# A change to a kernel

A Trainium2 kernel in Tile. Each change is traced through the code before it is run; then its result is given, and at the end why.

## The inputs

From the reference program:

~~~python
D_MODEL = 2048
BATCH = 1
SEQ = 256
DEPTH = 1
CHUNK = 64
EPS = 1e-6
A_WIDTH = D_MODEL
A_GROUPS = 8
A_GROUP_W = A_WIDTH // A_GROUPS
A_BLOCK = 128
B_HEAD_DIM = 128
B_HEADS = D_MODEL // B_HEAD_DIM
KV_LATENT = D_MODEL // 4
IDX_HEADS = D_MODEL // 128
IDX_DIM = 64
TOPK_MAX = 256
Q_BLOCK = 128
D_FF = ((8 * D_MODEL + 3 * 256 - 1) // (3 * 256)) * 256
SPLIT_SIZES = (2 * A_WIDTH, B_HEADS * B_HEAD_DIM, KV_LATENT, IDX_HEADS * IDX_DIM, IDX_DIM, IDX_HEADS, 2 * D_MODEL)
N_IN = 2 * A_WIDTH + B_HEADS * B_HEAD_DIM + KV_LATENT + IDX_HEADS * IDX_DIM + IDX_DIM + IDX_HEADS + 2 * D_MODEL
kernel_name = "hybrid_gmlp_dsa_block"
_first_inputs = setup_inputs
_narrow_inputs = setup_inputs
~~~

The reference program's inputs, by name, type and shape:

~~~text
x: float32 [1, 256, 2048]
norm1_g: float32 [1, 2048]
w_in: float32 [1, 2048, 11856]
a_ln_g: float32 [1, 2048]
a_ln_b: float32 [1, 2048]
a_w_s: float32 [1, 8, 128, 128]
a_b_s: float32 [1, 8, 128]
kv_norm_g: float32 [1, 512]
w_uk: float32 [1, 512, 16, 128]
w_uv: float32 [1, 512, 16, 128]
w_oa: float32 [1, 2048, 2048]
w_ob: float32 [1, 2048, 2048]
w_out: float32 [1, 2048, 2048]
norm2_g: float32 [1, 2048]
w_ff_gate: float32 [1, 2048, 5632]
w_ff_up: float32 [1, 2048, 5632]
w_ff_down: float32 [1, 5632, 2048]
final_g: float32 [2048]
~~~

## The kernel

This version passes the check below.

~~~python
from contextlib import ExitStack
import concourse.bass as bass
import concourse.tile as tile
from concourse import mybir
from concourse.masks import make_identity
from concourse._compat import with_exitstack
F32 = mybir.dt.float32
F32R = mybir.dt.float32r
BF16 = mybir.dt.bfloat16
I32 = mybir.dt.int32
AF = mybir.ActivationFunctionType
ALU = mybir.AluOpType
AX = mybir.AxisListType
P = 128
T = 256
D = 2048
KT = D // P
CHUNK = 64
EPS = 1e-6
HEADS = 16
LAT = 512
IDXH = 16
IDXD = 64
TOPK = 64
GROUPS = 8
FF = 5632
NFB = FF // 512
KVW = LAT + IDXD + IDXH
NEG = -1.0e38
MARK = -3.0e38
WARM = 8
@with_exitstack
def block_kernel(ctx: ExitStack, tc: tile.TileContext, a, out):
    nc = tc.nc
    const = ctx.enter_context(tc.tile_pool(name="const", bufs=1))
    wp = ctx.enter_context(tc.tile_pool(name="wp", bufs=4))
    tp = ctx.enter_context(tc.tile_pool(name="tp", bufs=24))
    np_ = ctx.enter_context(tc.tile_pool(name="np", bufs=11))
    sp = ctx.enter_context(tc.tile_pool(name="sp", bufs=1))
    acc_p = ctx.enter_context(tc.tile_pool(name="acc", bufs=4, space=bass.MemoryType.PSUM))
    aux_p = ctx.enter_context(tc.tile_pool(name="aux", bufs=4, space=bass.MemoryType.PSUM))
    def t_tile(name, dt=F32R):
        return tp.tile([P, 4, T], dt, tag="T", name=name)
    def n_tile(name):
        return np_.tile([P, 2, 512], F32, tag="N", name=name)
    def acc_tile(name):
        return acc_p.tile([P, 512], F32, tag="acc", name=name)
    def aux_tile(name):
        return aux_p.tile([P, 512], F32, tag="aux", name=name)
    def split(h, l, src, scale=None):
        hf = h.bitcast(F32)
        if scale is None:
            nc.scalar.activation(h, src, AF.Copy)
            nc.vector.tensor_tensor(l, src, hf, op=ALU.subtract)
        else:
            nc.scalar.activation(h, src, AF.Copy, scale=scale)
            nc.vector.scalar_tensor_tensor(l, src, scale, hf, op0=ALU.mult, op1=ALU.subtract)
    def wchunk(src, cols, keep=False):
        raw = wp.tile([P, 1024], F32, tag="raw", name="raw")
        if keep:
            h, l = (t_tile(z).rearrange("p a b -> p (a b)") for z in ("kept_h", "kept_l"))
        else:
            h = wp.tile([P, 1024], F32R, tag="wh", name="wh")
            l = wp.tile([P, 1024], F32R, tag="wl", name="wl")
        nc.sync.dma_start(raw[:, :cols], src)
        split(h[:, :cols], l[:, :cols], raw[:, :cols])
        return h, l
    def mm3(o, lh, ll, rh, rl, start, stop, **kw):
        nc.tensor.matmul(o, lh, rh, start=start, stop=False, **kw)
        nc.tensor.matmul(o, lh, rl, start=False, stop=False, **kw)
        nc.tensor.matmul(o, ll, rh, start=False, stop=stop, **kw)
    def nat_group(w, ks, x, name):
        acc = [acc_tile(f"{name}_{t}") for t in range(2)]
        for c in range(len(ks) // 2):
            wh, wl = wchunk(w[c], 1024)
            for j in range(2):
                i = 2 * c + j
                xh, xl = x(ks[i])
                for t in range(2):
                    s = slice(t * P, (t + 1) * P)
                    mm3(acc[t], xh[:, s], xl[:, s], wh[:, j * 512:(j + 1) * 512],
                        wl[:, j * 512:(j + 1) * 512], i == 0, i == len(ks) - 1)
        return acc
    def tr_group(w, ks, x, name, bank=acc_tile, beside=None):
        acc = [bank(f"{name}_{b}").rearrange("p (c t) -> p c t", c=2) for b in range(2)]
        for c in range(len(ks) // 2):
            wh, wl = wchunk(w[c], 1024)
            for j in range(2):
                i = 2 * c + j
                xh, xl = x(ks[i])
                for ct in range(4):
                    s = slice(j * 512 + ct * P, j * 512 + (ct + 1) * P)
                    o = acc[ct // 2][:, ct % 2, :]
                    last = i == len(ks) - 1
                    nc.tensor.matmul(o, wh[:, s], xh, start=(i == 0 and ct % 2 == 0), stop=False,
                                     skip_group_check=True)
                    nc.tensor.matmul(o, wh[:, s], xl, start=False, stop=False, skip_group_check=True)
                    nc.tensor.matmul(o, wl[:, s], xh, start=False, stop=last, skip_group_check=True)
            if beside is not None:
                beside(c)
        return acc
    def rsqrt(dst, src, mul, add, m, name):
        v = sp.tile([P, m], F32, tag=f"rs_v{m}", name=f"{name}_v", bufs=2)
        y = sp.tile([P, m], F32, tag=f"rs_y{m}", name=f"{name}_y", bufs=2)
        w = sp.tile([P, m], F32, tag=f"rs_w{m}", name=f"{name}_w", bufs=2)
        nc.vector.tensor_scalar(v, src, mul, add, op0=ALU.mult, op1=ALU.add)
        nc.vector.tensor_scalar(y.bitcast(I32), v.bitcast(I32), -0.5, 1597463007.0,
                                op0=ALU.mult, op1=ALU.add)
        for three in (3.0, 12.0, 768.0):
            if m == 1:
                nc.vector.scalar_tensor_tensor(w, y, y, v, op0=ALU.mult, op1=ALU.mult)
            else:
                nc.vector.tensor_tensor(w, y, y, op=ALU.mult)
                nc.vector.tensor_tensor(w, w, v, op=ALU.mult)
            nc.vector.scalar_tensor_tensor(y, w, three, y, op0=ALU.subtract, op1=ALU.mult)
        nc.vector.tensor_scalar(dst, y, -1.0 / 8192.0, None, op0=ALU.mult)
    def transposed(src, name, h, l, scale=None):
        for b in range(2):
            pt = aux_tile(f"{name}_pt{b}").rearrange("p (c t) -> p c t", c=2)
            for c in range(2):
                for t in range(2):
                    ct = 2 * b + c
                    nc.tensor.transpose(pt[:, c, t * P:(t + 1) * P], src[:, t, ct * P:(ct + 1) * P], ident)
            if scale is None:
                split(h[:, 2 * b:2 * b + 2], l[:, 2 * b:2 * b + 2], pt)
            else:
                for c in range(2):
                    ct = 2 * b + c
                    split(h[:, ct], l[:, ct], pt[:, c], scale=scale[:, ct:ct + 1])
    warm = const.tile([P, 512], BF16, name="warm")
    nc.vector.memset(warm, 0.0)
    table = const.tile([P, 1], BF16, name="table")
    nc.scalar.activation(table, warm[:, :1], AF.Copy)
    wps = aux_tile("warm_ps")
    for _ in range(WARM):
        nc.tensor.matmul(wps, warm[:, :P], warm, start=True, stop=True)
    xh_t = [t_tile(f"xh{i}") for i in range(4)]
    xl_t = [t_tile(f"xl{i}") for i in range(4)]
    xr_t = [n_tile(f"xr{i}").rearrange("p a b -> p (a b)").rearrange("p (k t) -> p k t", t=T) for i in range(4)]
    cols = const.tile([P, 44], F32, name="cols")
    g1, g2, gkv, bs = cols[:, 0:16], cols[:, 16:32], cols[:, 32:36], cols[:, 36:44]
    def x_load(k, n):
        nc.sync.dma_start(xr_t[k // 4][:, k % 4:k % 4 + n], a["xT"][:, k:k + n, :])
    def x_split(k):
        i, j = k // 4, k % 4
        split(xh_t[i][:, j], xl_t[i][:, j], xr_t[i][:, j], scale=g1[:, k:k + 1])
    def x_of(k):
        return xh_t[k // 4][:, k % 4], xl_t[k // 4][:, k % 4]
    ident = const.tile([P, P], F32, name="ident")
    make_identity(nc, ident)
    kd_h = sp.tile([P, 2, T], F32R, name="kd_h")
    kd_l = sp.tile([P, 2, T], F32R, name="kd_l")
    nc.gpsimd.memset(kd_h.bitcast(F32), 0.0)
    nc.gpsimd.memset(kd_l.bitcast(F32), 0.0)
    x_nat = a["x"].rearrange("(t p) (n c) -> n p t c", p=P, c=512)
    def sumsq(ss, src, n):
        for t in range(2):
            junk = sp.tile([P, 512], BF16, tag="junk", name="junk")
            nc.scalar.activation(junk, src[:, t], AF.Square, accum_out=ss[:, n, t:t + 1])
    def row_rstd(ss, name):
        s2 = sp.tile([P, 2], F32, name=f"{name}_s2")
        nc.vector.tensor_reduce(s2, ss.rearrange("p n t -> p t n"), axis=AX.X, op=ALU.add)
        r = const.tile([P, 2], F32, name=f"{name}_r")
        rsqrt(r, s2, 1.0 / D, EPS, 2, name)
        return r
    ss1 = sp.tile([P, 4, 2], F32, name="ss1")
    KS = list(range(KT))
    HW = KVW // 2
    kv = [[acc_tile(f"kv{b}{t}") for t in range(2)] for b in range(2)]
    for k in range(KT):
        wh, wl = wchunk(a["w_kv"][k], KVW)
        if k < 2 or k % 2 == 0:
            x_load(k, 1 if k < 2 else 2)
        if k == 0:
            nc.sync.dma_start(cols, a["cols"])
        x_split(k)
        xh, xl = x_of(k)
        for b in range(2):
            for t in range(2):
                s = slice(t * P, (t + 1) * P)
                mm3(kv[b][t][:, :HW], xh[:, s], xl[:, s], wh[:, b * HW:(b + 1) * HW],
                    wl[:, b * HW:(b + 1) * HW], k == 0, k == KT - 1)
    qi = []
    def index_queries(g, bank, beside=None):
        acc = tr_group(a["w_qi"][g], KS, x_of, f"qi{g}", bank, beside)
        h, l = t_tile(f"qih{g}"), t_tile(f"qil{g}")
        for b in range(2):
            split(h[:, 2 * b:2 * b + 2], l[:, 2 * b:2 * b + 2], acc[b])
        qi.append((h, l))
    def x_sums(c):
        if 0 < c < 5:
            xn = n_tile(f"xn{c}")
            nc.sync.dma_start(xn, x_nat[c - 1])
            sumsq(ss1, xn, c - 1)
    index_queries(0, aux_tile, x_sums)
    r1 = row_rstd(ss1, "r1")
    c_n = n_tile("c_n")
    kk = sp.tile([P, 2, 2, IDXD], F32, name="kk")
    wi = sp.tile([P, 2, IDXH], F32, name="wi")
    ssk = sp.tile([P, 2], F32, name="ssk")
    rk = sp.tile([P, 2], F32, name="rk")
    o1 = LAT - HW
    for t in range(2):
        r = r1[:, t:t + 1]
        nc.scalar.activation(c_n[:, t, :HW], kv[0][t][:, :HW], AF.Copy, scale=r)
        nc.scalar.activation(c_n[:, t, HW:], kv[1][t][:, :o1], AF.Copy, scale=r)
        for j in range(2):
            nc.vector.tensor_scalar(kk[:, t, j], kv[1][t][:, o1:o1 + IDXD], r, None, op0=ALU.mult)
        nc.vector.tensor_scalar(wi[:, t], kv[1][t][:, o1 + IDXD:HW], r, r, op0=ALU.mult, op1=ALU.mult)
        junk = sp.tile([P, 512], BF16, tag="junk", name="junk")
        nc.scalar.activation(junk, c_n[:, t], AF.Square, accum_out=ssk[:, t:t + 1])
    pk = aux_tile("pk")
    for t in range(2):
        nc.tensor.transpose(pk[:, t * P:(t + 1) * P], kk[:, t].rearrange("p a b -> p (a b)"), ident)
    for j in range(2):
        s = slice(64 * j, 64 * j + 64)
        split(kd_h[s, j], kd_l[s, j], pk[s, :T])
    rsqrt(rk, ssk, 1.0 / LAT, EPS, 2, "rk")
    for t in range(2):
        nc.vector.tensor_scalar(c_n[:, t], c_n[:, t], rk[:, t:t + 1], None, op0=ALU.mult)
    def c_of(k):
        return cT_h[:, k], cT_l[:, k]
    index_queries(1, acc_tile)
    cT_h, cT_l = t_tile("cT_h"), t_tile("cT_l")
    transposed(c_n, "cT", cT_h, cT_l, scale=gkv)
    score = [sp.tile([P, w], F32, name=f"score{i}") for i, w in enumerate((P, T))]
    def score_pair(hp):
        qh, ql = (z[:, hp % 4] for z in qi[hp // 4])
        for t in range(2):
            w = (t + 1) * P
            ps = aux_tile("lg").rearrange("p (a s) -> p a s", a=2)[:, :, :w]
            s = slice(t * P, (t + 1) * P)
            mm3(ps, qh[:, s], ql[:, s], kd_h[:, :, :w], kd_l[:, :, :w], True, True)
            rl = sp.tile([P, 2, T], F32, tag="z", name="rl", bufs=2)
            nc.scalar.activation(rl[:, :, :w], ps, AF.Relu, scale=(IDXD * IDXH) ** -0.5)
            for j in range(2):
                c = 2 * hp + j
                if c == 0:
                    nc.vector.tensor_scalar(score[t], rl[:, j, :w], wi[:, t, c:c + 1], None, op0=ALU.mult)
                else:
                    nc.vector.scalar_tensor_tensor(score[t], rl[:, j, :w], wi[:, t, c:c + 1], score[t],
                                                   op0=ALU.mult, op1=ALU.add)
    for hp in range(8):
        score_pair(hp)
    keep = sp.tile([P, T + P], F32, name="keep")
    for t in (1, 0):
        w = (t + 1) * P
        nc.vector.memset(score[t][0:CHUNK, w - CHUNK:w], NEG)
        for i in range(TOPK // 8):
            m8 = sp.tile([P, 8], F32, tag="m8", name="m8", bufs=2)
            nc.vector.max(m8, score[t])
            nc.vector.match_replace(score[t], m8, score[t], MARK)
        nc.vector.tensor_scalar(keep[:, :T] if t else keep[:, T:], score[t], 0.5 * (NEG + MARK), -1.0e30,
                                op0=ALU.is_gt, op1=ALU.mult)
    ascale = sp.tile([P, 2], F32, name="ascale")
    for t in range(2):
        nc.vector.tensor_scalar(ascale[:, 1 - t:2 - t], r1[:, t:t + 1], P ** -0.5, None, op0=ALU.mult)
    stats = sp.tile([P, 2, 4, 6], F32, name="stats")
    v_t, u_t = [], []
    def v_group(n):
        acc = nat_group(a["w_z"][4 + n], KS, x_of, f"v{n}")
        v = n_tile(f"v{n}")
        for t in range(2):
            nc.scalar.activation(v[:, t], acc[t], AF.Gelu_apprx_tanh, scale=r1[:, t:t + 1])
            nc.vector.bn_stats(stats[:, t, n], v[:, t])
        v_t.append(v)
    def u_group(n):
        acc = nat_group(a["w_z"][n], KS, x_of, f"u{n}")
        u = n_tile(f"u{n}")
        for t in range(2):
            nc.scalar.activation(u[:, t], acc[t], AF.Gelu_apprx_tanh, scale=r1[:, t:t + 1])
        u_t.append(u)
    for n in range(4):
        v_group(n)
    mv = sp.tile([P, 2, 2], F32, name="mv")
    rv = sp.tile([P, 2], F32, name="rv")
    for t in range(2):
        nc.vector.bn_aggr(mv[:, t], stats[:, t])
    rsqrt(rv, mv[:, :, 1], 1.0, EPS, 2, "rv")
    def layer_norm(n):
        gb = n_tile(f"gb{n}")
        nc.sync.dma_start(gb, a["ln"][n:n + 1].partition_broadcast(P))
        for t in range(2):
            nc.vector.tensor_scalar(v_t[n][:, t], v_t[n][:, t], mv[:, t, 0:1], rv[:, t:t + 1],
                                    op0=ALU.subtract, op1=ALU.mult)
        for j, op in ((0, ALU.mult), (1, ALU.add)):
            nc.vector.tensor_tensor(v_t[n], v_t[n], gb[:, j:j + 1].to_broadcast([P, 2, 512]), op=op)
    yb = []
    def attention(n):
        q = t_tile(f"q{n}", F32)
        acc = tr_group(a["w_q"][n], KS, x_of, f"q{n}")
        for b in range(2):
            nc.vector.tensor_copy(q[:, 2 * b:2 * b + 2], acc[b])
        k = t_tile(f"k{n}", F32)
        acc = tr_group(a["w_uk"][n], list(range(4)), c_of, f"k{n}")
        for b in range(2):
            nc.scalar.activation(k[:, 2 * b:2 * b + 2], acc[b], AF.Copy)
        v = t_tile(f"vv{n}", F32).rearrange("p a b -> p (a b)").rearrange("p (t c) -> p t c", t=2)
        acc = nat_group(a["w_uv"][n], list(range(4)), c_of, f"vv{n}")
        for t in range(2):
            nc.vector.tensor_copy(v[:, t], acc[t])
        yh, yl = t_tile(f"ybh{n}"), t_tile(f"ybl{n}")
        yb.append((yh, yl))
        po = None
        for i in range(4):
            ps = aux_tile("att")
            nc.tensor.matmul(ps[:, :T], q[:, i, P:], k[:, i], start=True, stop=True)
            nc.tensor.matmul(ps[:, T:T + P], q[:, i, :P], k[:, i, :P], start=True, stop=True)
            z = sp.tile([P, T + P], F32, tag="z", name="z", bufs=2)
            mx = sp.tile([P, 2], F32, tag="mx", name="mx", bufs=2)
            sm = sp.tile([P, 2], F32, tag="sm", name="sm", bufs=2)
            nc.vector.tensor_tensor(z, ps[:, :T + P], keep, op=ALU.add)
            parts = (slice(0, T), slice(T, T + P))
            for j, s in enumerate(parts):
                nc.vector.tensor_reduce(mx[:, j:j + 1], z[:, s], axis=AX.X, op=ALU.max)
            nc.vector.scalar_tensor_tensor(mx, mx, -1.0, ascale, op0=ALU.mult, op1=ALU.mult)
            for j, s in enumerate(parts):
                nc.scalar.activation(z[:, s], z[:, s], AF.Exp, scale=ascale[:, j:j + 1], bias=mx[:, j:j + 1],
                                     accum_out=sm[:, j:j + 1])
            nc.vector.reciprocal(sm, sm)
            for j, s in enumerate(parts):
                nc.vector.tensor_scalar(z[:, s], z[:, s], sm[:, j:j + 1], None, op0=ALU.mult)
            pt = aux_tile("pT")
            nc.tensor.transpose(pt[:, :P], z[:, T:], ident)
            nc.tensor.transpose(pt[:, P:T], z[:, :P], ident)
            nc.tensor.transpose(pt[:, T:T + P], z[:, P:T], ident)
            pts = sp.tile([P, T + P], F32, tag="pts", name="pts", bufs=2)
            nc.scalar.activation(pts, pt[:, :T + P], AF.Copy)
            if i % 2 == 0:
                po = aux_tile("po").rearrange("p (h t) -> p h t", h=2)
            hs = slice(i * P, (i + 1) * P)
            nc.tensor.matmul(po[:, i % 2], v[:, 0, hs], pts[:, :T], start=True, stop=False)
            nc.tensor.matmul(po[:, i % 2, P:], v[:, 1, hs], pts[:, T:], start=False, stop=True)
            if i % 2 == 1:
                split(yh[:, i - 1:i + 1], yl[:, i - 1:i + 1], po)
    for n in range(4):
        attention(n)
        u_group(n)
        layer_norm(n)
    ws = n_tile("ws").rearrange("p a b -> p (a b)").rearrange("p (g q) -> p g q", g=GROUPS)
    nc.vector.memset(ws[CHUNK:, :, :CHUNK], 0.0)
    nc.sync.dma_start(ws[:CHUNK], a["wsT"][:CHUNK])
    nc.sync.dma_start(ws[CHUNK:, :, CHUNK:], a["wsT"][CHUNK:, :, CHUNK:])
    ya = []
    for n in range(4):
        for j in range(2):
            g = 2 * n + j
            s = slice(256 * j, 256 * j + 256)
            ps = aux_tile("sv").rearrange("p (t c) -> p t c", t=2)
            nc.tensor.matmul(ps, ws[:, g], v_t[n][:, :, s], start=True, stop=True)
            nc.vector.scalar_tensor_tensor(u_t[n][:, :, s], ps, bs[:, g:g + 1], u_t[n][:, :, s],
                                           op0=ALU.add, op1=ALU.mult)
        h, l = t_tile(f"yah{n}"), t_tile(f"yal{n}")
        transposed(u_t[n], f"ya{n}", h, l)
        ya.append((h, l))
    def of(pairs):
        def f(k):
            h, l = pairs[k // 4]
            return h[:, k % 4], l[:, k % 4]
        return f
    def gate(g):
        acc = nat_group(a["w_g"][g], KS, x_of, f"g{g}")
        o = n_tile(f"gate{g}")
        for t in range(2):
            nc.scalar.activation(o[:, t], acc[t], AF.Sigmoid, scale=r1[:, t:t + 1])
        return o
    mix, mx_t = [], []
    for n in range(4):
        ga = gate(n)
        acc = nat_group(a["w_oa"][n], KS, of(ya), f"oa{n}")
        for t in range(2):
            nc.vector.tensor_tensor(ga[:, t], acc[t], ga[:, t], op=ALU.mult)
        mix.append(ga)
    for n in range(4):
        gb = gate(4 + n)
        acc = nat_group(a["w_ob"][n], KS, of(yb), f"ob{n}")
        for t in range(2):
            nc.vector.tensor_tensor(gb[:, t], acc[t], gb[:, t], op=ALU.mult)
            nc.vector.tensor_tensor(mix[n][:, t], mix[n][:, t], gb[:, t], op=ALU.add)
        h, l = t_tile(f"mxh{n}"), t_tile(f"mxl{n}")
        transposed(mix[n], f"mx{n}", h, l)
        mx_t.append((h, l))
    ss2 = sp.tile([P, 4, 2], F32, name="ss2")
    hn, hT = [], []
    for n in range(4):
        hx = n_tile(f"h{n}")
        nc.sync.dma_start(hx, x_nat[n])
        acc = nat_group(a["w_out"][n], KS, of(mx_t), f"out{n}")
        for t in range(2):
            nc.vector.tensor_tensor(hx[:, t], acc[t], hx[:, t], op=ALU.add)
        h, l = t_tile(f"hh{n}"), t_tile(f"hl{n}")
        transposed(hx, f"h{n}", h, l, scale=g2[:, 4 * n:4 * n + 4])
        sumsq(ss2, hx, n)
        hn.append(hx)
        hT.append((h, l))
    r2 = row_rstd(ss2, "r2")
    at = []
    def ff_block(b):
        acc = nat_group(a["w_fg"][b], KS, of(hT), f"fg{b}")
        s = n_tile(f"s{b}")
        for t in range(2):
            nc.scalar.activation(s[:, t], acc[t], AF.Silu, scale=r2[:, t:t + 1])
        acc = nat_group(a["w_fu"][b], KS, of(hT), f"fu{b}")
        for t in range(2):
            nc.vector.scalar_tensor_tensor(s[:, t], acc[t], r2[:, t:t + 1], s[:, t], op0=ALU.mult, op1=ALU.mult)
        h, l = t_tile(f"ah{b}"), t_tile(f"al{b}")
        transposed(s, f"a{b}", h, l)
        at.append((h, l))
    def down(b0, b1, n):
        acc = nat_group(a["w_fd"][n, 2 * b0:2 * b1], list(range(4 * b0, 4 * b1)), of(at), f"fd{n}")
        for t in range(2):
            nc.vector.tensor_tensor(hn[n][:, t], acc[t], hn[n][:, t], op=ALU.add)
    ends = (4, 8, NFB - 1)
    b0 = done = 0
    kept = []
    for e in ends:
        for b in range(done, e + 1):
            ff_block(b)
        done = e + 1
        for n in range(4):
            down(b0, e, n)
            if e == NFB - 1:
                kept.append([wchunk(a["w_fd"][n, 2 * e + c], 1024, keep=True) for c in range(2)])
        b0 = e
    fg = []
    for i in range(2):
        f = n_tile(f"fg{i}")
        nc.sync.dma_start(f, a["final_g"][i:i + 1].partition_broadcast(P))
        fg.append(f)
    o_nat = out.rearrange("(t p) (n c) -> t p n c", p=P, c=512)
    xh, xl = at[-1]
    def last(t, n, c0, w, ss):
        acc = acc_tile(f"last{n}")[:, :w]
        s = slice(t * P, (t + 1) * P)
        for k in range(4):
            wh, wl = (z[:, (k % 2) * 512 + c0:(k % 2) * 512 + c0 + w] for z in kept[n][k // 2])
            mm3(acc, xh[:, k, s], xl[:, k, s], wh, wl, k == 0, k == 3)
        h = hn[n][:, t, c0:c0 + w]
        nc.vector.tensor_tensor(h, acc, h, op=ALU.add)
        junk = sp.tile([P, 512], BF16, tag="junk", name="junk")
        nc.scalar.activation(junk[:, :w], h, AF.Square, accum_out=ss)
    for t in range(2):
        ss = sp.tile([P, 5], F32, tag="ss3", name="ss3", bufs=2)
        part = sp.tile([P, 1], F32, tag="part3", name="part3", bufs=2)
        r = sp.tile([P, 1], F32, tag="r3", name="r3", bufs=2)
        for n in range(3):
            last(t, n, 0, 512, ss[:, n:n + 1])
            nc.vector.tensor_tensor(hn[n][:, t], hn[n][:, t], fg[n // 2][:, n % 2], op=ALU.mult)
        last(t, 3, 0, 256, ss[:, 3:4])
        nc.vector.tensor_reduce(part, ss[:, :4], axis=AX.X, op=ALU.add)
        nc.vector.tensor_scalar(part, part, 1.0 / D, EPS, op0=ALU.mult, op1=ALU.add)
        last(t, 3, 256, 256, ss[:, 4:5])
        rsqrt(r, ss[:, 4:5], 1.0 / D, part, 1, "r3")
        for n in (2, 0, 3, 1):
            h = hn[n][:, t]
            if n < 2:
                nc.scalar.activation(h, h, AF.Copy, scale=r)
            elif n == 2:
                nc.vector.tensor_scalar(h, h, r, None, op0=ALU.mult)
            else:
                nc.vector.scalar_tensor_tensor(h, h, r, fg[1][:, 1], op0=ALU.mult, op1=ALU.mult)
            nc.sync.dma_start(o_nat[t, :, n], h)
def _layout(np, i):
    x = np.asarray(i["x"])[0]
    def chunks(w, width=512, per=2):
        k, n = w.shape
        w = w.reshape(k // (P * per), per, P, n // width, width)
        return np.ascontiguousarray(w.transpose(3, 0, 2, 1, 4)).reshape(n // width, k // (P * per), P, per * width)
    w_in = np.asarray(i["w_in"])[0]
    cuts = np.cumsum([2 * D, D, LAT, IDXH * IDXD, IDXD, IDXH])
    z, q, c, qi, ki, wi, g = np.split(w_in, cuts, axis=1)
    col = lambda v: np.asarray(v).reshape(-1, P).T
    ln = np.stack([np.asarray(i["a_ln_g"])[0].reshape(4, 512), np.asarray(i["a_ln_b"])[0].reshape(4, 512)], 1)
    return {
        "x": x,
        "xT": x.T.reshape(KT, P, T).transpose(1, 0, 2),
        "cols": np.concatenate([col(i["norm1_g"][0]), col(i["norm2_g"][0]), col(i["kv_norm_g"][0]),
                                np.asarray(i["a_b_s"])[0].T], axis=1),
        "ln": ln,
        "wsT": np.asarray(i["a_w_s"])[0].transpose(2, 0, 1),
        "w_kv": np.concatenate([c, ki, wi], axis=1).reshape(KT, P, KVW),
        "w_qi": chunks(qi),
        "w_q": chunks(q),
        "w_z": chunks(z),
        "w_g": chunks(g),
        "w_uk": chunks(np.asarray(i["w_uk"])[0].reshape(LAT, D)),
        "w_uv": chunks(np.asarray(i["w_uv"])[0].reshape(LAT, D)),
        "w_oa": chunks(np.asarray(i["w_oa"])[0]),
        "w_ob": chunks(np.asarray(i["w_ob"])[0]),
        "w_out": chunks(np.asarray(i["w_out"])[0]),
        "w_fg": chunks(np.asarray(i["w_ff_gate"])[0]),
        "w_fu": chunks(np.asarray(i["w_ff_up"])[0]),
        "w_fd": chunks(np.asarray(i["w_ff_down"])[0]),
        "final_g": np.asarray(i["final_g"]).reshape(2, 2, 512),
    }
def kernel(**inputs):
    import numpy as np
    import concourse.bacc as bacc
    from concourse.bass_utils import run_bass_kernel_spmd
    nc = bacc.Bacc("TRN2", target_bir_lowering=False, num_devices=1)
    arrays, a = {}, {}
    for name, v in _layout(np, inputs).items():
        v = np.ascontiguousarray(v)
        arrays[f"in_{name}"] = v
        a[name] = nc.dram_tensor(f"in_{name}", v.shape, mybir.dt.from_np(v.dtype), kind="ExternalInput").ap()
    out = nc.dram_tensor("out", (T, D), F32, kind="ExternalOutput").ap()
    with tile.TileContext(nc) as tc:
        block_kernel(tc, a, out)
    r = run_bass_kernel_spmd(nc, [arrays], core_ids=[0])
    return r.results[0]["out"].reshape(1, T, D)
~~~

## The check

Each version is built for the chip and then run in the instruction-level simulator with its race detector on. The run must end, and the outputs must be finite and agree with the reference within bounds. A version can fail by a data race, a semaphore race, a deadlock, NaN or inf, wrong values, a read of memory that it has not written, or a refusal by the build. The simulator fills memory that was never written with NaN and refuses most reads of bytes that still belong to an earlier tile. Tile gives a tile its slot at its first write; tiles of one tag take their slots in the order in which the code first writes them, while other ready work may be reordered; a deadlock over slots is found when the kernel is built. The race detector takes semaphore waits and drains, with what follows from them, as order. Queue order serves between TensorE's matmuls and transposes, except in the row-tile case below; on another engine it does not order a compute instruction's write after an earlier compute instruction's read, whatever the distance. It also counts as data races, when nothing orders them, two engines on one PSUM bank and 32-partition quadrant, reads included; two matmuls from different row tiles of one tiling mode into one bank and quadrant; and two Pool instructions in which different Q7 cores both read or both write the same 16 partitions, the cores being counted from each operand's start partition. A wait on an engine's compute instruction covers its earlier compute instructions. Most reads of SBUF or PSUM bytes last written under another tensor's name are refused, padding included.

## Change 1, to the kernel above

~~~diff
--- before.py
+++ after.py
@@ -69,6 +69,11 @@
         nc.tensor.matmul(o, lh, rh, start=start, stop=False, **kw)
         nc.tensor.matmul(o, lh, rl, start=False, stop=False, **kw)
         nc.tensor.matmul(o, ll, rh, start=False, stop=stop, **kw)
+    def mm3_beside(products, start, stop):
+        for i in range(3):
+            for o, lh, ll, rh, rl, first in products:
+                nc.tensor.matmul(o, (lh, lh, ll)[i], (rh, rl, rh)[i], start=start and first and i == 0,
+                                 stop=stop and i == 2, skip_group_check=True)
     def nat_group(w, ks, x, name):
         acc = [acc_tile(f"{name}_{t}") for t in range(2)]
         for c in range(len(ks) // 2):
@@ -76,10 +81,9 @@
             for j in range(2):
                 i = 2 * c + j
                 xh, xl = x(ks[i])
-                for t in range(2):
-                    s = slice(t * P, (t + 1) * P)
-                    mm3(acc[t], xh[:, s], xl[:, s], wh[:, j * 512:(j + 1) * 512],
-                        wl[:, j * 512:(j + 1) * 512], i == 0, i == len(ks) - 1)
+                cs = slice(j * 512, (j + 1) * 512)
+                mm3_beside([(acc[t], xh[:, s], xl[:, s], wh[:, cs], wl[:, cs], True)
+                            for t, s in enumerate((slice(0, P), slice(P, T)))], i == 0, i == len(ks) - 1)
         return acc
     def tr_group(w, ks, x, name, bank=acc_tile, beside=None):
         acc = [bank(f"{name}_{b}").rearrange("p (c t) -> p c t", c=2) for b in range(2)]
@@ -88,14 +92,10 @@
             for j in range(2):
                 i = 2 * c + j
                 xh, xl = x(ks[i])
-                for ct in range(4):
-                    s = slice(j * 512 + ct * P, j * 512 + (ct + 1) * P)
-                    o = acc[ct // 2][:, ct % 2, :]
-                    last = i == len(ks) - 1
-                    nc.tensor.matmul(o, wh[:, s], xh, start=(i == 0 and ct % 2 == 0), stop=False,
-                                     skip_group_check=True)
-                    nc.tensor.matmul(o, wh[:, s], xl, start=False, stop=False, skip_group_check=True)
-                    nc.tensor.matmul(o, wl[:, s], xh, start=False, stop=last, skip_group_check=True)
+                cut = [slice(j * 512 + ct * P, j * 512 + (ct + 1) * P) for ct in range(4)]
+                for e in range(2):
+                    mm3_beside([(acc[b][:, e], wh[:, cut[2 * b + e]], wl[:, cut[2 * b + e]], xh, xl, e == 0)
+                                for b in range(2)], i == 0, i == len(ks) - 1)
             if beside is not None:
                 beside(c)
         return acc
~~~

### Trace

1. The hunks, in order.
- Hunk 1 adds `mm3_beside(products, start, stop)`: TensorE matmuls only, the pass index `i` outermost and the products innermost, `start=start and first and i == 0`, `stop=stop and i == 2`, `skip_group_check=True`. It allocates no tile.
- Hunk 2, in `nat_group`, replaces two `mm3` calls by one `mm3_beside` over `acc[0]` and `acc[1]` (tag `acc`, `[P, 512]` fp32, one bank each). It reads `xh`, `xl`, `wh[:, cs]` and `wl[:, cs]`.
- Hunk 3, in `tr_group`, replaces the `ct` loop by two `mm3_beside` calls, `e = 0, 1`, each over `acc[0][:, e]` and `acc[1][:, e]` (tag `acc`, or `aux` for `index_queries(0, aux_tile, x_sums)`). It reads `wh`/`wl` at `cut[2 * b + e]`, and `xh`, `xl`.
- No pool, tag, `bufs`, shape, DMA or explicit semaphore changes. `mm3` stays for `kv`, `score_pair` and `last`.

2. Hunk 1, operand pairs. The tuple unpacks as `o, lh, ll, rh, rl, first`. Pass 0 issues `(lh, rh)`, pass 1 `(lh, rl)`, pass 2 `(ll, rh)`. `mm3` issues the same three pairs in the same order. Does the inner `i` clobber the caller's `i`? It is local to `mm3_beside`, and the caller's `i == 0` and `i == len(ks) - 1` are evaluated into booleans before the call. `start and first and i == 0` is a chain of booleans and yields a boolean.

3. Hunk 2, operands. The tuple is `(acc[t], xh[:, s], xl[:, s], wh[:, cs], wl[:, cs], True)`, so `lh = xh`, `ll = xl`, `rh = wh`, `rl = wl`, as in the old `mm3` call. With `P = 128` and `T = 256` the slices are `0:128` for `t = 0` and `128:256` for `t = 1`, equal to the old `slice(t * P, (t + 1) * P)`. `cs` is `0:512` for `j = 0` and `512:1024` for `j = 1`. The stationary operand is `[128, 128]` fp32r, the moving one `[128, 512]` fp32r, the output 512 fp32, one bank. Each matmul has the operands of one old matmul.

4. Hunk 2, flags by hand, with A for `acc[0]` and B for `acc[1]`.
- `i = 0` (`c = 0, j = 0`): A xh·wh start, B xh·wh start, A xh·wl, B xh·wl, A xl·wh, B xl·wh.
- `i = 7` (`c = 3, j = 1`, columns `512:1024`): six matmuls with neither flag.
- `i = 15`: the fifth and sixth matmuls carry `stop`.
For `w_uv`, `ks` has 4 entries and the last trip is `i = 3`. For `down`, the ranges (0,4), (4,8), (8,10) give 16, 16 and 8 entries.
Does B's `start` clear A's written-bits between A's first and second matmul? The Trainium skill, "PSUM — Partial Sum Buffer", states that a first matmul clears the bits of the bank holding its output, and only that bank, on the quadrants it writes. A and B are two live `[P, 512]` fp32 tiles of 2 KiB per partition, each a whole bank. B's start cannot reach A. In the old code both groups were already open together from `i = 0` to the end, since `t` looped inside `i`.

5. Hunk 3, operands. The tuple is `(acc[b][:, e], wh[:, cut], wl[:, cut], xh, xl, e == 0)`, so `lh = wh`, `ll = wl`, `rh = xh`, `rl = xl`. The passes give `(wh, xh)`, `(wh, xl)`, `(wl, xh)`, the three old lines. The old mapping was `acc[ct // 2][:, ct % 2, :]` with columns `j * 512 + ct * P`. The new one sets `ct = 2 * b + e`, so `ct // 2 = b` and `ct % 2 = e`. For `j = 1`:
- `e = 0`: `b = 0` takes `cut[0] = 512:640`, `b = 1` takes `cut[2] = 768:896`.
- `e = 1`: `b = 0` takes `cut[1] = 640:768`, `b = 1` takes `cut[3] = 896:1024`.
All four lie inside the 1024 columns that `wchunk(w[c], 1024)` wrote. `acc[b][:, e]` on the `p c t` view is `[128, 256]`, the same region as `[:, e, :]`; `po[:, i % 2]` uses this indexing form as a matmul output.

6. Hunk 3, two groups in one bank. Each bank holds group `e = 0` in columns `0:256` and group `e = 1` in columns `256:512`. Can a start wipe a partial sum, or can a group without a start add onto stale data? Trip `i = 0`, bank `acc[0]`:
- `e = 0`, pass 0: start, clears the bits of the whole bank on all four quadrants (128 output partitions), writes `0:256`, sets those bits.
- `e = 0`, passes 1 and 2: add onto `0:256`.
- `e = 1`, pass 0: `first` is false, no start; the bits of `256:512` are clear, so it overwrites and sets them.
- `e = 1`, passes 1 and 2: add.
The same page gives this as a working idiom: one start on the first matmul issued in the bank, later groups in disjoint columns. The `e` loop is outside, so the start precedes every `e = 1` matmul. Bank `acc[1]` gets its own start in `e = 0`, pass 0, second product. For `i = 1` to `15` the argument `start` is false. At `i = 15`, `e = 0` pass 2 carries `stop` and `e = 1` follows in the same bank with six matmuls across both banks; `stop` leaves the bits alone, and the old code also ran `ct = 1` after the stop of `ct = 0`. The sequence seen by each single bank is identical to the old one; only the interleaving between banks differs.

7. Order on TensorE. The Trainium skill, "TensorE: Matmul & The Clock Gate", states that matmuls start and end in program order, with only weight loads pulled ahead. All operands span 128 partitions from partition 0, so every matmul is in one row tile and queue order serves. Neighbouring matmuls within a call now alternate banks. Readers (`split`, `tensor_copy`, `activation` on `acc[b]`) stand after the function returns and depend on the last write to their tile, tracked by Tile. Each element receives its terms in the same order as before, so the sums are unchanged.

8. Slots. Does the second accumulator's earlier first write close a cycle? `acc[1]` is now first written by the second matmul, against the fourth (`nat_group`) or seventh (`tr_group`) before. The order of first writes stays `acc[0]`, then `acc[1]`. The slot it waits for is released by readers of an earlier group: with `bufs=4` and two tiles per group, those readers were traced before this group and depend on none of its matmuls. For `qi0`, `warm_ps` has no reader and `aux` has three other slots free. For `qi1`, the four `kv` tiles are released by the `c_n`, `kk` and `wi` instructions, which need `r1` and precede `index_queries(1, acc_tile)`. The matmuls now traced behind that first write read `wh`, `wl`, `xh`, `xl` of the same trip `i = 0`, which also could not finish before without `acc[1]`. `wh` and `wl` lifetimes stay within one `c`. `beside(c)` keeps its place after both `j`.

9. Build. `nat_group` gains `skip_group_check=True`, which by its name and its use in the old `tr_group` removes a check. Instruction counts are equal: 6 per `i` in `nat_group`, 12 in `tr_group`. No space grows.

10. Weighing. No fault was found. The riskiest new access is the startless first matmul into `acc[b][:, 1]`, now issued after the other bank's start and passes. It is closed by `start=start and first and i == 0` with `first = (e == 0)` and `for e in range(2)` outermost, which gives each bank exactly one start, on its first matmul. The version is forecast to pass, with the same values as before.

Verdict before the run: it passes the check (chance of passing: 95 in 100).

### Result

The version passed the check. It also gave the right result on a Trainium2 chip.

## Why change 1 passed

A near version read memory that it had not written, or went out of bounds:

~~~text
RuntimeError: Attempt to read data for sbuf tensor ss1_111 (id: 24) accessed memory that's partially uninitialized
~~~

From that version to this one:

~~~diff
--- before.py
+++ after.py
@@ -94,6 +94,6 @@
                 xh, xl = x(ks[i])
                 cut = [slice(j * 512 + ct * P, j * 512 + (ct + 1) * P) for ct in range(4)]
-                for c in range(2):
-                    mm3_beside([(acc[b][:, c], wh[:, cut[2 * b + c]], wl[:, cut[2 * b + c]], xh, xl, c == 0)
+                for e in range(2):
+                    mm3_beside([(acc[b][:, e], wh[:, cut[2 * b + e]], wl[:, cut[2 * b + e]], xh, xl, e == 0)
                                 for b in range(2)], i == 0, i == len(ks) - 1)
             if beside is not None:
~~~

The change reorders matmuls between banks and leaves each bank's own sequence as it was. The Trainium skill, "PSUM — Partial Sum Buffer", gives the rule: a start clears the written-bits of its own bank only, and later groups in disjoint columns may begin without one. `first` being `e == 0`, with `for e in range(2)` outside the passes, keeps one start per bank.

The easier break is a Python rule, read from the code: a `for` statement rebinds its name in the enclosing function. `tr_group` reads `c` after the new loop, in `i = 2 * c + j` and in `beside(c)`. The name `e` is used nowhere else in `tr_group`, so in the `qi0` call `c` runs 0 to 7, and `x_sums` with `c` from 1 to 4 fills `ss1[:, 0]` to `ss1[:, 3]`.

The near version wrote `for c in range(2)`, which leaves `c` at 1. All eight `beside(c)` calls become `x_sums(1)`, which writes `ss1[:, 0]` alone. The message names `ss1_111` as partially uninitialized but not the reader, which is likely the `tensor_reduce` in `row_rstd(ss1, "r1")`: it reads all four entries.

The same rebinding makes `i` equal 3 on every `j = 1` trip, so `x(ks[3])` meets the wrong weights in every chunk but `w[1]`. That would give wrong sums.

The trace in hindsight. Step 6 decided the PSUM side: one start per bank, the per-bank order unchanged. The risk that the near version shows was covered only in part. Step 2 tested name clobbering for `i` alone, and step 8's "`beside(c)` keeps its place after both `j`" checked the position of the call, not that `c` keeps its value past the new loop. Step 9 rested on a guess about `skip_group_check=True` from its name; the build and the run settle that the flag is accepted in `nat_group`. The chip run settles that the interleaving across banks gives the right result there.

To carry over. When a change adds a `for` statement inside an existing loop, check its variable name against every name the enclosing function reads afterwards, here `c` in `i = 2 * c + j` and `beside(c)`. When it interleaves accumulation groups, check that each PSUM bank and quadrant shared by two open groups in disjoint columns still gets one start, on its first matmul.
